# A change to a kernel

A Trainium2 kernel in raw Bass. Each change is traced through the code before it is run; then its result is given, and at the end why.

## The inputs

From the reference program:

~~~python
D_MODEL = 1024
BATCH = 1
SEQ = 512
DEPTH = 1
D_SSM = 512
SSM_GROUP = 16
N_SSM_GROUPS = D_SSM // SSM_GROUP
SSM_STATE = 64
D_ATTN = 512
HEAD_DIM = 64
N_HEADS = D_ATTN // HEAD_DIM
D_MIX = D_SSM + D_ATTN
D_IN = D_SSM + 3 * D_ATTN
MOBA_BLOCK = 256
MOBA_TOPK = 3
Q_CHUNK = 32
N_BUCKETS = 32
MAX_DISTANCE = 128
N_MEM = 256
X_HEADS = 4
X_HEAD_DIM = 128
D_X = X_HEADS * X_HEAD_DIM
D_FF = 2816
CONV_W = 3
EPS = 1e-6
NEG = -1e30
kernel_name = 'hybrid_s5_moba_memxattn_convffn'
~~~

The reference program's inputs, by name, type and shape:

~~~text
x: float32 [1, 512, 1024]
mem: float32 [1, 256, 1024]
norm_mix: float32 [1, 1024]
w_in: float32 [1, 1024, 2048]
attn_qn: float32 [1, 64]
attn_kn: float32 [1, 64]
ssm_lam_re: float32 [1, 32, 64]
ssm_lam_im: float32 [1, 32, 64]
ssm_log_step: float32 [1, 32]
ssm_b_re: float32 [1, 32, 64, 16]
ssm_b_im: float32 [1, 32, 64, 16]
ssm_c_re: float32 [1, 32, 16, 64]
ssm_c_im: float32 [1, 32, 16, 64]
ssm_d: float32 [1, 512]
ssm_w_glu: float32 [1, 512, 512]
ssm_b_glu: float32 [1, 512]
gnorm_ssm: float32 [1, 512]
gnorm_attn: float32 [1, 512]
w_out: float32 [1, 1024, 1024]
rel_bias: float32 [32, 8]
norm_xattn: float32 [1, 1024]
norm_mem: float32 [1, 1024]
x_wq: float32 [1, 1024, 512]
x_wkv: float32 [1, 1024, 1024]
x_wo: float32 [1, 512, 1024]
x_qn: float32 [1, 128]
x_kn: float32 [1, 128]
norm_ffn: float32 [1, 1024]
ffn_w_up: float32 [1, 1024, 5632]
ffn_conv_w: float32 [1, 3, 1, 5632]
ffn_conv_b: float32 [1, 5632]
ffn_w_down: float32 [1, 2816, 1024]
~~~

## The kernel

This version passes the check below. Parts that the changes do not touch are left out, as marked.

~~~python
import math
from contextlib import ExitStack
import numpy as np
import concourse.bass as bass
from concourse import mybir
T = 512
TT = T // 128
D = 1024
KD = D // 128
DS = 512
G, CG, NS = 32, 16, 64
GP = G // 2
H, HD = 8, 64
M = 256
MT = M // 128
XH, XD = 4, 128
# ... lines 17 to 26 left out
GAINS = [("norm_xattn", 8), ("norm_mem", 8), ("norm_ffn", 8), ("gnorm_ssm", 4),
         ("gnorm_attn", 4), ("ssm_d", 4), ("ssm_b_glu", 4), ("x_qn", 1), ("x_kn", 1),
# ... lines 29 to 32 left out
for _n, _k in GAINS:
    COL[_n] = _at
    _at += _k
NG = _at
U_SSM, U_Q, U_K, U_V, U_MK, U_GLU = 0, 4, 8, 12, 16, 20
U_MV, U_OUT, U_XQ, U_XO, U_UP, U_DOWN = 22, 26, 34, 38, 42, 86
U_OA = U_OUT + 4
U_END = U_DOWN + FT
MK_AT = [0, 2, 4, 6]
# ... lines 42 to 49 stand in the diff
    for y in range(384):
        dist = 255 - y
        if dist < 0:
            t[NB, y] = 1.0
            continue
        b = dist
        if dist >= half:
            b = min(half + int(math.log(dist / half) / math.log(MAXD / half) * (NB - half)), NB - 1)
        t[b, y] += 1.0
        t[NB - 1, y] -= 1.0
    return t
def layer(nc, A, out):
    f32, f32r = mybir.dt.float32, mybir.dt.float32r
    ALU, ACT, AX = mybir.AluOpType, mybir.ActivationFunctionType, mybir.AxisListType
# ... lines 64 to 67 left out
    with ctx:
        def sb(name, shape, dt=f32):
            return ctx.enter_context(nc.sbuf_tensor(name, shape, dt))
        def sem(name):
            return ctx.enter_context(nc.semaphore(name))
        wring = sb("wring", [128, 4, 2, 1024], f32r)
        xs = sb("xs", [128, 2, KD, T], f32r)
# ... lines 75 to 85 left out
        nmx = sb("nmx", [128, 48])
# ... lines 87 to 99 left out
        bias = region(0, H, 512)
# ... lines 101 to 115 left out
        pbuf = region(R0, 2, 512)
# ... lines 117 to 119 left out
        kxT = region(R0 + 5120, XH, M)
# ... lines 121 to 137 left out
        qT = region(R2, 4, T)
# ... lines 139 to 143 left out
        pb = [ctx.enter_context(nc.psum_tensor(f"pb{i}", [128, 512], f32)) for i in range(8)]
# ... lines 145 to 163 left out
        bank_free = [sem(f"bank_free{i}") for i in range(8)]
# ... lines 165 to 169 left out
        xr_ready, ssr_ready, x2r_ready = sem("xr_ready"), sem("ssr_ready"), sem("x2r_ready")
# ... lines 171 to 177 left out
        logit_ready, pv_done = sem("logit_ready"), sem("pv_done")
        conv_ready, gate_ready = sem("conv_ready"), sem("gate_ready")
        hff_ready, res_ready = sem("hff_ready"), sem("res_ready")
        uses, fills = {}, [0] * 8
        def use(bank, name):
            uses[name] = (bank, fills[bank])
            fills[bank] += 1
        def plan():
            use(4, "lam")
            for d in range(KD):
                use(d, f"x{d}")
            use(4, "xb"); use(5, "par"); use(6, "cr"); use(7, "cm"); use(6, "relb")
            for m in range(4):
                use(m, f"u{m}")
            for i in range(4):
                use(4 + i, f"m{i}")
            def sa(q):
                use(4, f"w1r{q}"); use(5, f"w1i{q}"); use(6, f"ka{q}"); use(7, f"kb{q}")
            def sbq(q):
                use(4, f"vr{q}"); use(5, f"vi{q}")
            for p in "qkv":
                for t in range(TT):
                    use(t, f"{p}{t}")
            sa(0); sbq(0); sa(1); use(6, "ye0"); use(7, "yo0"); sbq(1)
            for t in range(TT):
                use(4 + t, f"qt{t}")
            sa(2); use(6, "ye1"); use(7, "yo1"); sbq(2); sa(3); use(6, "ye2"); use(7, "yo2"); sbq(3)
            for t in range(TT):
                use(4 + t, f"kt{t}")
            use(6, "ye3"); use(7, "yo3")
            for s in range(TT * H):
                use(3 + s % 3, f"sc{s}"); use(6, f"pt{s}")
            for t in range(TT):
                use(7, f"pv{t}")
            use(0, "mk0"); use(1, "mk1")
            use(2, "z0"); use(0, "z1"); use(1, "z2"); use(2, "z3")
            use(2, "ya0"); use(2, "ss"); use(2, "bc"); use(2, "ya1")
            use(0, "mv0"); use(1, "mv1"); use(0, "kx0"); use(1, "kx1")
            for t in range(TT):
                for half in range(2):
                    use((2 * t + half) % 3, f"g{t}{half}")
                if t == 1:
                    use(2, "ya2")
            use(6, "ya3")
            for t in range(TT):
                for half in range(2):
                    use((2 * t + half) % 4, f"o{t}{half}")
                    use(4 + (2 * t + half) % 4, f"x2{t}{half}")
            for t in range(TT):
                use(t, f"qx{t}"); use(t, f"qxt{t}")
            for s in range(TT * XH):
                use(4 + s % 2, f"xs{s}"); use(6, f"xp{s}")
            for t in range(TT):
                use(7, f"xpv{t}"); use(2 * t % 4, f"xo{t}")
                for half in range(2):
                    use((2 * t + half) % 4, f"w{t}{half}")
            for t in range(TT):
                for half in range(2):
                    use(4 + (2 * t + half) % 4, f"x3{t}{half}")
            for j in range(2 * FT):
                use(j % 4, f"f{j}")
            for b in range(8):
                use(b, f"d{b}")
        plan()
        DONE = {m: f"u{m}" for m in range(4)}
        DONE.update({U_Q + 3: "q3", U_K + 3: "k3", U_V + 3: "v3", U_MK + 3: "mk1", U_MV + 3: "mv1",
                     U_GLU: "z1", U_GLU + 1: "z3", U_OUT + 1: "g30", U_OUT + 3: "g31",
                     U_OA + 1: "o30", U_OA + 3: "o31", U_XQ + 3: "qx3", U_XO + 1: "w30", U_XO + 3: "w31"})
        DONE.update({U_UP + j: f"f{j}" for j in range(2 * FT)})
        def wait_unit(eng, u, r=0):
            if u in DONE:
                bank, n = uses[DONE[u]]
                eng.wait_ge(bank_full[bank], r + (n + 1))
            else:
                eng.wait_ge(unit_used, r * 4 + sum(v not in DONE for v in range(u + 1)))
        def fill(pe, name, r=0):
            bank, n = uses[name]
            if n > 0:
                pe.wait_ge(bank_free[bank], r + n)
            return pb[bank]
        def filled(ins, name):
            ins.then_inc(bank_full[uses[name][0]], 1)
        def read(eng, name, r=0):
            bank, n = uses[name]
            eng.wait_ge(bank_full[bank], r + (n + 1))
            return pb[bank]
        def drained(ins, name):
            ins.then_inc(bank_free[uses[name][0]], 1)
        def after_drain(eng, name, r=0):
            bank, n = uses[name]
            eng.wait_ge(bank_free[bank], r + (n + 1))
        def wait_values(eng, s, heads, bank, before):
            if s % heads == heads - 1:
# ... lines 271 to 276 stand in the diff
            n = (s // H + 1) * 128
            drained(copy(ptb[:, s % 2, 0:n], read(eng, f"pt{s}")[:, 0:n]), f"pt{s}")
        def xp_evac(eng, copy, s):
            if s >= 2:
                wait_values(eng, s - 2, XH, "xpv", TT * (H - 1))
            drained(copy(ptb[:, s % 2, 0:M], read(eng, f"xp{s}")[:, 0:M]), f"xp{s}")
        def to_tokens(a):
            return a.rearrange("p (k i) -> p i k", i=L)
        w_in = A["w_in"][0].rearrange("(k p) n -> p k n", p=128)
# ... lines 286 to 292 left out
        def chunk_src(c, r=0):
# ... lines 294 to 307 left out
            if u < U_XQ:
                j, p = (u - U_OUT) // 4, (u - U_OUT) // 2 % 2
                return w_out[:, 4 * j:4 * j + 4, 512 * p:512 * p + 512]
            if u < U_XO:
                j = (u - U_XQ) // 2
                return w_xq[:, 4 * j:4 * j + 4, :]
            if u < U_UP:
                p = (u - U_XO) // 2
# ... lines 316 to 345 left out
        def unit_gain(u):
            if U_OA <= u < U_XQ:
                return COL["gnorm_attn"] + 2 * ((u - U_OA) % 2)
            if U_XQ <= u < U_XO:
                return COL["norm_xattn"] + 2 * (u - U_XQ)
            return None
        def split_hi(act, u, r=0):
            act.wait_ge(raw_in[u // 2 % 2], r * 16 + 16 * (u // 4 + 1))
            if u >= 4:
                wait_unit(act, u - 4, r)
            g = unit_gain(u)
            if g is None:
                ins = nc.scalar.activation(w_unit(u, 0), raw_unit(u), ACT.Copy)
            else:
                for k in range(2):
                    ins = nc.scalar.activation(w_unit(u, 0)[:, k, :], raw_unit(u)[:, k, :], ACT.Copy,
                                               scale=gcol[:, g + k:g + k + 1])
            ins.then_inc(hi_done, 1)
        def split_lo(dve, u, r=0):
            dve.wait_ge(hi_done, r * 4 + (u + 1))
            g = unit_gain(u)
            if g is None:
                ins = nc.vector.tensor_tensor(w_unit(u, 1), raw_unit(u), w_unit(u, 0).bitcast(f32), ALU.subtract)
            else:
                for k in range(2):
                    ins = nc.vector.scalar_tensor_tensor(
                        out=w_unit(u, 1)[:, k, :], in0=raw_unit(u)[:, k, :], scalar=gcol[:, g + k:g + k + 1],
                        in1=w_unit(u, 0)[:, k, :].bitcast(f32), op0=ALU.mult, op1=ALU.subtract)
            ins.then_inc(lo_done, 1)
# ... lines 375 to 413 left out
        def _(sync):
# ... lines 415 to 504 left out
            sync.dma_start(bias[:, :, 256:512], skew).then_inc(bias_in, 16)
# ... lines 506 to 510 left out
            for c in range(12, U_UP // 2):
                load_chunk(sync, c)
                if c == U_XQ // 2 + 1:
                    sync.wait_ge(logit_ready, TT * H)
# ... lines 515 to 529 left out
        def _(pool):
# ... lines 531 to 545 left out
            nc.gpsimd.affine_select(out=ident[:, :], in_=ident[:, :], compare_op=ALU.not_equal,
                                    fill=1.0, base=0, pattern=[[-1, 128]], channel_multiplier=1)\
# ... lines 548 to 575 left out
            def quarter(q):
                g0 = q * QP
                if q >= 1:
                    bank, n = uses[f"w1i{q - 1}"]
                    pool.wait_ge(bank_full[bank], n + 1)
# ... lines 581 to 623 left out
        def _(act):
# ... lines 625 to 629 left out
            def A_(o, i, f, **k):
                return nc.scalar.activation(o, i, f, **k)
            def inv_root(name):
# ... lines 633 to 637 left out
                A_(ev(rs, name), rt[:, 0, 0:w], ACT.Exp, scale=-0.5).then_inc(rs_ready, 1)
            def act_split(name, dst, gain=1.0):
                A_(dst, read(act, name)[:, :], ACT.Copy, scale=gain).then_inc(act_hi, 1)
# ... lines 641 to 644 left out
            A_(sp[:, 2, :], lam[:, 2 * GP:3 * GP], ACT.Exp).then_inc(stp_ready, 1)
# ... lines 646 to 648 left out
            A_(sp[:, 6, :], sp[:, 3, :], ACT.Exp, scale=float(L)).then_inc(mag_ready, 1)
            act.wait_ge(ang_ready, 1)
            A_(sp[:, 8, :], sp[:, 7, :], ACT.Sin)
            A_(sp[:, 10, :], sp[:, 9, :], ACT.Sin).then_inc(sin_ready, 1)
# ... lines 653 to 664 left out
            drained(A_(ccol[:, :, :], p[:, 64:64 + 176].rearrange("p (a b) -> p a b", a=4), ACT.Copy), "par")
            for i, name in enumerate(("cr", "cm")):
# ... lines 667 to 673 left out
                drained(ins, name)
            p = read(act, "relb")
            drained(A_(yst[0:H, 0:384], p[0:H, 0:384], ACT.Copy), "relb")
# ... lines 677 to 689 left out
            def evac(name, dst, src=lambda p: p[:, :]):
                drained(A_(dst, src(read(act, name)), ACT.Copy), name)
# ... lines 692 to 700 left out
            def y_out(q):
                if q >= 1:
                    act.wait_ge(sy_out[q - 1], 16)
                for b, n in enumerate("eo"):
                    drained(A_(yb.rearrange("p (a b k) -> p a b k", b=2, k=NC)[:, :, b, :],
                               read(act, f"y{n}{q}")[:, 0:QP * NC].rearrange("p (a k) -> p a k", a=QP), ACT.Copy),
                            f"y{n}{q}")
            def rows(name, dst):
                for t in range(TT):
                    c = EVC["x"] + t
                    drained(A_(dst[:, t, :], read(act, f"{name}{t}")[:, :], ACT.Copy, scale=rs[:, c:c + 1]), f"{name}{t}")
            split_hi(act, 8)
            split_hi(act, 9)
            weights_in(0)
            split_hi(act, 10)
            after_drain(act, "u3")
            rows("q", qk)
            split_hi(act, 11)
            weights_in(1)
            inv_root("q")
            split_hi(act, 12)
            y_out(0)
            split_hi(act, 13)
            weights_in(2)
            split_hi(act, 14)
# ... lines 726 to 729 left out
            split_hi(act, 15)
            weights_in(3)
            inv_root("k")
            split_hi(act, 16)
            y_out(2)
            split_hi(act, 17)
            split_hi(act, 18)
            y_out(3)
            def gelu(q):
                act.wait_ge(zz_ready, q + 1)
                A_(uT[:, q, :], uT[:, q, :], ACT.Gelu_apprx_tanh).then_inc(gelu_ready, 1)
# ... lines 741 to 743 left out
            split_hi(act, 19)
            def tile_hi(name, dst):
                A_(dst, read(act, name)[:, :].rearrange("p (a n) -> p a n", a=4), ACT.Copy).then_inc(act_hi, 1)
            def ya_hi(t):
                tile_hi(f"ya{t}", xs[:, 0, 4:8, t * 128:(t + 1) * 128])
# ... lines 749 to 751 left out
            def probabilities(s):
# ... lines 753 to 756 left out
                act.wait_ge(logit_ready, s + 1)
                drained(A_(pbuf[:, s % 2, 0:n], p[:, 0:n], ACT.Exp, scale=-1.0, bias=nmx[:, s:s + 1],
                           accum_out=lsum[:, s:s + 1]), f"sc{s}")
            probabilities(0)
            for s in range(TT * H):
                if s % 2 == 1:
                    pt_evac(act, lambda o, i: A_(o, i, ACT.Copy), s - 1)
                if s + 1 < TT * H:
                    probabilities(s + 1)
                if s in SPLIT_AT:
                    split_hi(act, SPLIT_AT[s])
# ... lines 768 to 772 left out
                if s - 1 in GLU_AT:
                    m = GLU_AT.index(s - 1)
                    if m == 0:
                        act.wait_ge(hb_ready, 1)
                    drained(A_(sg[:, m, :], read(act, f"z{m}")[:, :], ACT.Tanh, scale=0.5, bias=hbglu[:, m:m + 1]), f"z{m}")
                if s - 3 in GLU_AT:
                    c = GLU_AT.index(s - 3)
                    act.wait_ge(y2_ready, c + 1)
                    A_(sg[:, c, :], uT[:, c, :], ACT.Square).then_inc(ysq_ready, 1)
                if s in YA_AT:
                    ya_square(YA_AT.index(s))
                if s - 1 in YA_AT:
                    ya_hi(YA_AT.index(s - 1))
                if s == 20:
                    evac("mv0", xv[:, 0, :])
                    evac("mv1", xv[:, 1, :])
                if s == 22:
                    for i in range(2):
                        drained(A_(kxT[:, 2 * i:2 * i + 2, :].rearrange("p h m -> p (h m)"), read(act, f"kx{i}")[:, :],
                                   ACT.Copy, scale=gcol[:, COL["x_kn"]:COL["x_kn"] + 1]), f"kx{i}")
                if s in (20, 21):
                    for c in (2 * (s - 20), 2 * (s - 20) + 1):
                        act.wait_ge(y3_ready, c + 1)
# ... lines 796 to 802 stand in the diff
            ya_hi(TT - 1)
            def x_hi(name, t):
                for half in range(2):
                    tile_hi(f"{name}{t}{half}", xs[:, 0, 4 * half:4 * half + 4, t * 128:(t + 1) * 128])
            def h_square(name, last_add, event, i, t):
                after_drain(act, f"{last_add}{t}1")
                row_square(act, event, i, hres[:, t, :])
            for t in range(TT):
                if t == TT - 1:
                    split_hi(act, U_XQ)
                    split_hi(act, U_XQ + 1)
                h_square("x2", "o", "x2", t, t)
                if t >= 1:
                    x_hi("x2", t - 1)
            split_hi(act, U_XQ + 2)
            split_hi(act, U_XQ + 3)
            x_hi("x2", TT - 1)
            act.wait_ge(x2r_ready, 1)
            def qx_rows(t):
                c = EVC["x2"] + t
                drained(A_(qk[:, t, :], read(act, f"qx{t}")[:, :], ACT.Copy, scale=rs[:, c:c + 1]), f"qx{t}")
            def xo_hi(t):
# ... lines 825 to 845 stand in the diff
            xo_hi(TT - 1)
            x_hi("x3", 0)
            split_hi(act, U_UP)
            x_hi("x3", 1)
            split_hi(act, U_UP + 1)
            h_square("x3", "w", "x32", 0, 2)
            split_hi(act, U_UP + 2)
            split_hi(act, U_UP + 3)
            h_square("x3", "w", "x33", 0, 3)
            x_hi("x3", 2)
            x_hi("x3", 3)
            def up_round(i, first=False, split=None):
                for j in range(4):
                    p = read(act, f"f{j}", i)
                    if not first:
                        act.wait_ge(hff_ready, i * 2 + (j % 2 - 1))
                    tap, shift = (ccol_flat[:, bass.ds(i * 2 + (c * 2 * FT + j % 2 + FT * (j // 2)), 1)] for c in (2, 3))
                    A_(cv[:, j, :], p[:, :], ACT.Identity, scale=tap, bias=shift).then_inc(conv_ready, 1)
                    split_next(act, split_hi, i, j)
                    if j < 2:
                        after_drain(act, f"f{j}", i)
                        A_(cv[:, j, :], cv[:, j, :], ACT.Silu).then_inc(gate_ready, 1)
            def down_hi(n, r=0):
# ... lines 869 to 871 left out
                A_(bs[:, 0, n % 4 * 512:n % 4 * 512 + 512], hff_flat[:, bass.ds(r * (4 * T) + n * T, T)], ACT.Copy)\
# ... lines 873 to 879 left out
            with act.Fori(0, FT // 4 - 1) as r:
                for n in range(4, 8):
                    split_hi(act, U_DOWN + n, r)
                    down_hi(n, r)
            for n in range(FT // 4 * 4, FT):
                split_hi(act, U_DOWN + n)
                down_hi(n)
        @block.vector
        def _(dve):
# ... lines 889 to 893 left out
            V = nc.vector
            def tt(o, a, b, op):
                return V.tensor_tensor(o, a, b, op)
            def ts(o, a, s1, s2, o1, o2):
                return V.tensor_scalar(o, a, s1, s2, o1, o2)
            def stt(o, a, s1, b, o1, o2):
                return V.scalar_tensor_tensor(out=o, in0=a, scalar=s1, in1=b, op0=o1, op1=o2)
# ... lines 901 to 907 left out
            def root(name, ready=None):
                w = EV[EVN[name]][1]
                if EVN[name] < EVN["mk"]:
                    dve.wait_ge(rs_ready, EVN[name] + 1)
                else:
                    dve.wait_ge(pow_ready, EVN[name] - EVN["mk"] + 1)
                r, t = ev(rs, name), rt[:, 1, 0:w]
                link(tt(t, r, r, ALU.mult))
                link(tt(t, t, ev(ms, name), ALU.mult))
                link(ts(t, t, -0.5, 1.5, ALU.mult, ALU.add))
                last = tt(r, r, t, ALU.mult)
                if ready is None:
                    link(last)
                else:
                    last.then_inc(ready, 1)
            def scale_rows(name, dst, src, tiles):
                for t in range(tiles):
                    c = EVC[name] + t
                    V.tensor_scalar_mul(dst[:, t, :], src[:, t, :], rs[:, c:c + 1]).then_inc(xn_ready, 1)
            def head_event(name, src, tiles, heads, pre):
                for t in tiles:
# ... lines 929 to 933 left out
                    link(V.reduce_sum(sq[:, c:c + heads], sqr.rearrange("p (h n) -> p h n", h=heads), AX.X))
                mean_sq(name)
            def head_rows(name, src, tiles, heads, width):
                root(name)
# ... lines 938 to 942 left out
            V.memset(ones[:, :], 1.0).then_inc(ones_ok, 1)
            V.memset(relb[NB:NB + 1, :], NEG).then_inc(relb_ok, 1)
            dve.wait_ge(par_in, 64)
            V.tensor_copy(prow[:, 2, :].rearrange("p (b n) -> p b n", b=2),
                          lsrow[:, :].unsqueeze(2).to_broadcast([GP, 2, NS])).then_inc(step_row, 1)
            p = read(dve, "lam")
            drained(V.tensor_copy(lam[:, :], p[:, 0:3 * GP + KD]), "lam")
# ... lines 950 to 952 left out
            link(V.tensor_scalar_min(c(11), lam[:, 0:GP], -1e-4))
# ... lines 954 to 961 left out
            link(V.tensor_scalar_sub(c(12), c(12), MAGIC))
# ... lines 963 to 999 left out
            for d in range(KD):
                g = lam[:, 3 * GP + d:3 * GP + d + 1]
                p = read(dve, f"x{d}")
                drained(lo_of(p[:, :], xs[:, 0, d, :], xs[:, 1, d, :], g), f"x{d}")
# ... lines 1004 to 1011 left out
            drained(V.tensor_copy(xbc, p[:, :]), "xb")
            after_drain(dve, "xb")
            by_step = lambda a: a.rearrange("p (k i) -> p i k", i=L)
            def u_evac(m):
                p = read(dve, f"u{m}")
                drained(tt(uT[:, m, :].rearrange("p (i k) -> p i k", i=L), by_step(p[:, :]), by_step(xbc), ALU.mult),
# ... lines 1018 to 1027 left out
            V.tensor_scalar_mul(hbglu[:, :], gcol[:, b:b + 4], 0.5).then_inc(hb_ready, 1)
# ... lines 1029 to 1032 left out
            for i in range(4):
# ... lines 1034 to 1039 left out
                drained(ins, f"m{i}")
            def weights_in(q):
                if q >= 2:
                    read(dve, f"vr{q - 2}")
                drained(V.tensor_copy(w1[:, q % 2, 0, :], read(dve, f"w1r{q}")[:, :]), f"w1r{q}")
            def scan(q):
# ... lines 1046 to 1057 left out
                drained(tt(t[3], vr, si, ALU.mult), f"vr{q}")
                tt(t[1], vi, si, ALU.mult)
                drained(tt(t[2], vi, co, ALU.mult), f"vi{q}")
# ... lines 1061 to 1079 left out
            def transposed(pre, dst, gain, scale, tiles=range(TT)):
                for t in tiles:
                    p = read(dve, f"{pre}{t}")
                    drained(ts(dst[:, :, t * 128:(t + 1) * 128], p[:, :].rearrange("p (a b) -> p a b", a=4),
                               gcol[:, COL[gain]:COL[gain] + 1], scale, ALU.mult, ALU.mult), f"{pre}{t}")
            split_lo(dve, 8)
            split_lo(dve, 9)
            weights_in(0)
            split_lo(dve, 10)
            scan(0)
            head_event("q", qk, range(TT), H, "q")
            split_lo(dve, 11)
            weights_in(1)
            head_rows("q", qk, range(TT), H, HD)
            split_lo(dve, 12)
            scan(1)
            split_lo(dve, 13)
            transposed("qt", qT, "attn_qn", HD ** -0.5)
            weights_in(2)
            skip_in(0)
            split_lo(dve, 14)
            scan(2)
            head_event("k", qk, range(TT), H, "k")
            split_lo(dve, 15)
# ... lines 1104 to 1106 left out
            split_lo(dve, 16)
            scan(3)
            split_lo(dve, 17)
            transposed("kt", kT, "attn_kn", 1.0)
            skip_in(2)
            split_lo(dve, 18)
            V.memset(bias[:, :, 0:256], 0.0).then_inc(far_zero, 1)
            split_lo(dve, 19)
            dve.wait_ge(far_zero, 1)
            dve.wait_ge(bias_in, 16)
            def normalise(bank, l0, heads, width, t):
                p = read(dve, bank)
                link(V.reciprocal(rl[:, 0:heads], lsum[:, l0:l0 + heads]))
                drained(tt(yrow[:, t, :].rearrange("p (h n) -> p h n", h=heads),
                           p[:, :].rearrange("p (h n) -> p h n", h=heads),
                           rl[:, 0:heads].unsqueeze(2).to_broadcast([128, heads, width]), ALU.mult), bank)
                after_drain(dve, bank)
            def tile_lo(name, hi, lo, last=True):
                ins = lo_of(read(dve, name)[:, :].rearrange("p (a n) -> p a n", a=4), hi, lo)
                drained(ins, name)
            def ya_lo(t):
                at = slice(t * 128, (t + 1) * 128)
                tile_lo(f"ya{t}", xs[:, 0, 4:8, at], xs[:, 1, 4:8, at])
            def residual(name, t, half, factor=1.0):
                o = hres[:, t, half * 512:(half + 1) * 512]
                drained(stt(o, read(dve, name)[:, :], factor, o, ALU.mult, ALU.add), name)
            def logits(s):
                h, n = s % H, (s // H + 1) * 128
                p = read(dve, f"sc{s}")
                V.tensor_tensor_reduce(out=p[:, 0:n], in0=p[:, 0:n], in1=bias[:, h, 512 - n:512], scale=-1.0,
                                       scalar=3.0e38, op0=ALU.add, op1=ALU.min,
                                       accum_out=nmx[:, s:s + 1]).then_inc(logit_ready, 1)
            logits(0)
            for s in range(TT * H):
# ... lines 1141 to 1145 left out
                if s >= 2 and s % 2 == 0:
                    pt_evac(dve, V.tensor_copy, s - 1)
                if s - 1 in SPLIT_AT:
                    split_lo(dve, SPLIT_AT[s - 1])
                if s == 4:
                    skip_in(3)
                if s == 8:
                    head_event("mk", mkrow, range(MT), XH, "mk")
                if s == 10:
                    head_rows("mk", mkrow, range(MT), XH, XD)
                if s - 1 in YA_AT:
                    ya_lo(YA_AT.index(s - 1))
                if s - 2 in GLU_AT:
                    m = GLU_AT.index(s - 2)
# ... lines 1160 to 1162 left out
                if s == 16:
                    p = read(dve, "ss")
                    drained(V.tensor_copy(ev(sq, "ss"), p[:, 0:TT]), "ss")
                    after_drain(dve, "ss")
                    mean_sq("ss")
                if s == 17:
                    root("ss", ssr_ready)
# ... lines 1170 to 1173 left out
                if s in (21, 22):
                    for cc in (2 * (s - 21), 2 * (s - 21) + 1):
                        g = gcol[:, COL["gnorm_ssm"] + cc:COL["gnorm_ssm"] + cc + 1]
                        dve.wait_ge(y3_ready, cc + 1)
                        ins = lo_of(uT[:, cc, :].rearrange("p (i k) -> p i k", i=L), to_tokens(xs[:, 0, cc, :]),
                                    to_tokens(xs[:, 1, cc, :]), g)
                        if cc == 3:
                            drained(ins, "bc")
                if s == 23:
                    dve.wait_ge(h_in, 16 * TT)
                for n in range(2 * TT):
# ... lines 1185 to 1191 stand in the diff
            residual("g31", TT - 1, 1)
            split_lo(dve, U_OA + 3)
            ya_lo(TT - 1)
            dve.wait_ge(sq_done, TT + MT + TT)
            mean_sq("ya")
            root("ya")
            def x_lo(name, t):
                for half in range(2):
                    at = (slice(4 * half, 4 * half + 4), slice(t * 128, (t + 1) * 128))
                    tile_lo(f"{name}{t}{half}", xs[:, 0, at[0], at[1]], xs[:, 1, at[0], at[1]])
            for half in range(2):
                for t in range(TT):
                    after_drain(dve, f"g{t}{half}")
# ... lines 1205 to 1213 stand in the diff
            dve.wait_ge(sq_done, TT + MT + TT + TT)
            mean_sq("x2")
            split_lo(dve, U_XQ + 3)
            x_lo("x2", TT - 1)
            root("x2", x2r_ready)
            def qx_event(t):
                head_event(f"qx{t}", qk, [t], XH, "qx")
            def qx_rows(t):
                head_rows(f"qx{t}", qk, [t], XH, XD)
            def xo_lo(t):
                v = [bs[:, i, :].rearrange("p (a n) -> p a n", a=4)[:, :, t * 128:(t + 1) * 128] for i in range(2)]
                tile_lo(f"xo{t}", v[0], v[1])
            def w_residual(t):
                for half in range(2):
                    if t == 0:
                        after_drain(dve, f"o{t}{half}")
                    residual(f"w{t}{half}", t, half)
            def x3_mean(t):
                dve.wait_ge(sq_done, 3 * TT + MT + t + 1)
                mean_sq(f"x3{t}")
            def x3_rows(t):
                root(f"x3{t}")
                if t == 0:
                    dve.wait_ge(gffn_in, 16)
                c = EVC[f"x3{t}"]
                stt(x3row[:, t % 2, :], hres[:, t, :], rs[:, c:c + 1], gffn, ALU.mult, ALU.mult).then_inc(xn_ready, 1)
            qx_event(0)
            qx_rows(0)
# ... lines 1242 to 1276 stand in the diff
            x3_rows(1)
            x_lo("x3", 0)
            split_lo(dve, U_UP)
            w_residual(2)
            x_lo("x3", 1)
            split_lo(dve, U_UP + 1)
            x3_mean(2)
            split_lo(dve, U_UP + 2)
            x3_rows(2)
            split_lo(dve, U_UP + 3)
            w_residual(3)
            x3_mean(3)
            x3_rows(3)
            x_lo("x3", 2)
            x_lo("x3", 3)
            before_up = n_step[0]
            def up_round(i):
                for j in range(4):
                    p = read(dve, f"f{j}", i)
                    dve.wait_ge(conv_ready, i * 4 + (j + 1))
                    o = cv[:, j, :]
                    tap = [ccol_flat[:, bass.ds(i * 2 + (c * 2 * FT + j % 2 + FT * (j // 2)), 1)] for c in (0, 1)]
                    stt(o[:, 1:], p[:, 0:T - 1], tap[1], o[:, 1:], ALU.mult, ALU.add).then_inc(dve_step, 1)
                    dve.wait_ge(dve_step, i * 4 + (before_up + j + 1))
                    drained(stt(o[:, 2:], p[:, 0:T - 2], tap[0], o[:, 2:], ALU.mult, ALU.add), f"f{j}")
                    split_next(dve, split_lo, i, j)
# ... lines 1303 to 1308 left out
            def down_lo(n, r=0):
                at = slice(n % 4 * 512, n % 4 * 512 + 512)
# ... lines 1311 to 1318 left out
            with dve.Fori(0, FT // 4 - 1) as r:
                for n in range(4, 8):
                    split_lo(dve, U_DOWN + n, r)
                    down_lo(n, r)
            for n in range(FT // 4 * 4, FT):
                split_lo(dve, U_DOWN + n)
# ... lines 1325 to 1330 left out
        def _(pe):
            def mm(o, l, r, start=True, stop=True):
                return nc.tensor.matmul(o, l, r, start=start, stop=stop)
            def tr(o, i):
                return nc.tensor.transpose(o, i, ident[0:i.shape[0], 0:i.shape[0]])
            def used(ins, u):
                if u in DONE:
                    filled(ins, DONE[u])
                else:
                    ins.then_inc(unit_used, 1)
            def cols_unit(u, kts, xhi, bank_names):
                pe.wait_ge(lo_done, u + 1)
                wh, wl = w_unit(u, 0), w_unit(u, 1)
                for i, name in enumerate(bank_names):
                    p = fill(pe, name)
                    for k in range(kts):
                        at = slice(i * 128, (i + 1) * 128)
                        last = mm3(p[:, :], wh[:, k, at], wl[:, k, at], xhi(0, k), xhi(1, k), k == 0, k == kts - 1)
                    filled(last, name)
            def rows_unit(u, u0, units, act_tile, tiles, names):
                pe.wait_ge(lo_done, u + 1)
                j = u - u0
                for t in range(tiles):
                    if j == 0:
                        fill(pe, names[t])
                    p = pb[uses[names[t]][0]]
# ... lines 1357 to 1360 left out
                    if j == units - 1:
                        filled(last, names[t])
                if j < units - 1:
                    last.then_inc(unit_used, 1)
            x_tile = lambda part, k, t: xs[:, part, k, t * 128:(t + 1) * 128]
            m_tile = lambda part, k, t: bs[:, part, k * M + t * 128:k * M + (t + 1) * 128]
# ... lines 1367 to 1373 left out
            p = fill(pe, "lam")
            for i in range(3):
                tr(p[:, i * GP:(i + 1) * GP], prow[:, i, :])
            filled(tr(p[:, 3 * GP:3 * GP + KD], nrow[:, :]), "lam")
            for t in range(TT):
                pe.wait_ge(x_in[t], 16)
                for d in range(KD):
                    p = fill(pe, f"x{d}") if t == 0 else pb[d]
                    last = tr(p[:, t * 128:(t + 1) * 128], xr[:, t, d * 128:(d + 1) * 128])
                    if t == TT - 1:
                        filled(last, f"x{d}")
            pe.wait_ge(lo_done, 1)
            p = fill(pe, "u0")
            for d in range(KD):
                after_drain(pe, f"x{d}")
                last = mm3(p[:, :], w_unit(0, 0)[:, d, :], w_unit(0, 1)[:, d, :], xs[:, 0, d, :], xs[:, 1, d, :],
                           d == 0, d == KD - 1)
            filled(last, "u0")
            def u_unit(m):
                cols_unit(U_SSM + m, KD, lambda part, k: xs[:, part, k, :], [f"u{m}"])
            def token_factors(name, event):
                p = fill(pe, name)
# ... lines 1396 to 1520 left out
            def values(s, heads, width, pt, bank, tiles, v):
                t, h = s // heads, s % heads
                after_drain(pe, f"{pt}{s}")
                p = fill(pe, f"{bank}{t}") if h == 0 else pb[uses[f"{bank}{t}"][0]]
                for a in range(tiles):
                    last = mm(p[:, h * width:(h + 1) * width], ptb[:, s % 2, a * 128:(a + 1) * 128],
                              v[:, a, h * width:(h + 1) * width], a == 0, a == tiles - 1)
                if h == heads - 1:
                    filled(last, f"{bank}{t}")
# ... lines 1530 to 1536 left out
            def glu_tile(m):
                u, at = U_GLU + m // 2, slice(m % 2 * 128, m % 2 * 128 + 128)
                pe.wait_ge(lo_done, u + 1)
                p = fill(pe, f"z{m}")
                for k in range(4):
                    last = mm3(p[:, :], w_unit(u, 0)[:, k, at], w_unit(u, 1)[:, k, at], xs[:, 0, 4 + k, :],
                               xs[:, 1, 4 + k, :], k == 0, k == 3)
                filled(last, f"z{m}")
            def piece(t, i, u0, units, act_tile, name):
# ... lines 1546 to 1548 left out
                p = fill(pe, name(t, half)) if j == 0 else pb[uses[name(t, half)][0]]
# ... lines 1550 to 1553 left out
                if j == units - 1:
                    filled(last, name(t, half))
# ... lines 1556 to 1559 left out
            def tile_transposes(name, src):
                p = fill(pe, name)
                for a in range(4):
                    last = tr(p[:, a * 128:(a + 1) * 128], src[:, a * 128:(a + 1) * 128])
                filled(last, name)
# ... lines 1565 to 1569 left out
            for s in range(TT * H):
                if s + 2 < TT * H:
                    scores(s + 2)
                if s in MK_AT:
                    rows_unit(U_MK + MK_AT.index(s), U_MK, 4, m_tile, MT, names("mk", MT))
                if s in GLU_AT:
                    if s == GLU_AT[0]:
                        pe.wait_ge(glu_in, NQ)
                    glu_tile(GLU_AT.index(s))
                if s in MV_AT:
                    rows_unit(U_MV + MV_AT.index(s), U_MV, 4, m_tile, MT, names("mv", MT))
# ... lines 1581 to 1588 left out
                if s in YA_AT:
                    ya_transposes(YA_AT.index(s))
                if s == 15:
                    pe.wait_ge(ones_ok, 1)
                    pe.wait_ge(ysq_ready, 4)
                    p = fill(pe, "ss")
                    for t in range(TT):
                        for c in range(4):
                            last = mm(p[:, t:t + 1], sg[:, c, t * 128:(t + 1) * 128], ones[:, 0:1], c == 0, c == 3)
                    filled(last, "ss")
                if s == 21:
                    pe.wait_ge(xn_ready, NMK)
                    for i in range(2):
                        p = fill(pe, f"kx{i}")
                        for h in range(2):
                            for t in range(MT):
                                last = tr(p[:, h * M + t * 128:h * M + (t + 1) * 128],
                                          mkrow[:, t, (2 * i + h) * XD:(2 * i + h + 1) * XD])
                        filled(last, f"kx{i}")
# ... lines 1608 to 1611 left out
            def out_piece(t, i):
                piece(t, i, U_OA, 2, lambda part, k, t: x_tile(part, 4 + k, t), lambda t, half: f"o{t}{half}")
            def xq_piece(t, i):
                piece(t, i, U_XQ, 4, x_tile, lambda t, half: f"qx{t}")
            def xo_piece(t, i):
                piece(t, i, U_XO, 2, o_tile, lambda t, half: f"w{t}{half}")
# ... lines 1618 to 1620 left out
            def x2_transposes(t):
                after_drain(pe, f"o{t}0")
                after_drain(pe, f"o{t}1")
                h_transposes("x2", t, hres[:, t, :])
            for t in range(TT):
                if t == 1:
                    ya_transposes(TT - 1)
                after_drain(pe, f"ya{t}")
                for i in range(4):
# ... lines 1630 to 1636 stand in the diff
            for t in range(2):
# ... lines 1638 to 1643 stand in the diff
            def x_scores(s):
# ... lines 1645 to 1652 stand in the diff
            def x3_transposes(t):
                pe.wait_ge(xn_ready, NMK + TT + t + 1)
                h_transposes("x3", t, x3row[:, t % 2, :])
            after_drain(pe, "kx0")
            after_drain(pe, "kx1")
            after_drain(pe, "mv0")
            after_drain(pe, "mv1")
            qx_transposes(0)
            x2_ready(2)
# ... lines 1662 to 1672 stand in the diff
                    xq_piece((s + 2) // XH + 2, (s + 2) % XH)
                elif s >= 2 * XH:
                    if s % XH == 0:
                        after_drain(pe, f"xo{s // XH - 2}")
                    xo_piece(s // XH - 2, s % XH)
                prob_transposes("xp", "xs", s, MT)
                if s >= 1:
                    values(s - 1, XH, XD, "xp", "xpv", MT, xv)
                if s in (6, 10, 14):
                    xo_transposes((s - 6) // 4)
            values(TT * XH - 1, XH, XD, "xp", "xpv", MT, xv)
# ... lines 1684 to 1693 left out
            def up_half(k, half):
                u, at = U_UP + k, slice(half * 256, half * 256 + 256)
                if half == 0:
                    pe.wait_ge(lo_done, u + 1)
                    fill(pe, f"f{k}")
                p = pb[uses[f"f{k}"][0]]
                for kk in range(KD):
                    last = mm3(p[:, at], w_unit(u, 0)[:, kk, :], w_unit(u, 1)[:, kk, :], xs[:, 0, kk, at],
                               xs[:, 1, kk, at], kk == 0, kk == KD - 1)
                if half == 1:
                    filled(last, f"f{k}")
            for half in range(2):
                for t in (2 * half, 2 * half + 1):
                    after_drain(pe, f"x3{t}0")
                    after_drain(pe, f"x3{t}1")
# ... lines 1709 to 1712 left out
            with pe.Fori(1, FT // 2) as i:
                for j in range(4):
                    pe.wait_ge(lo_done, i * 4 + (U_UP + j + 1))
                    p = fill(pe, f"f{j}", i)
                    for kk in range(KD):
                        last = mm3(p[:, :], w_unit(U_UP + j, 0)[:, kk, :], w_unit(U_UP + j, 1)[:, kk, :],
                                   xs[:, 0, kk, :], xs[:, 1, kk, :], kk == 0, kk == KD - 1)
                    filled(last, f"f{j}")
            def down_unit(n, r=0):
# ... lines 1722 to 1724 left out
                for b in range(8):
                    t, half = b // 2, b % 2
                    p = fill(pe, f"d{b}") if n == 0 else pb[b]
                    at = slice(n % 4 * 512 + t * 128, n % 4 * 512 + (t + 1) * 128)
                    cols = slice(half * 512, (half + 1) * 512)
                    last = mm3(p[:, :], bs[:, 0, at], bs[:, 1, at], w_unit(u, 0)[:, 0, cols], w_unit(u, 1)[:, 0, cols],
                               n == 0, n == FT - 1)
                    if n == FT - 1:
                        filled(last, f"d{b}")
# ... lines 1734 to 1740 left out
INPUTS = ["x", "mem", "norm_mix", "w_in", "attn_qn", "attn_kn", "ssm_lam_re", "ssm_lam_im", "ssm_log_step",
          "ssm_b_re", "ssm_b_im", "ssm_c_re", "ssm_c_im", "ssm_d", "ssm_w_glu", "ssm_b_glu", "gnorm_ssm",
          "gnorm_attn", "w_out", "rel_bias", "norm_xattn", "norm_mem", "x_wq", "x_wkv", "x_wo", "x_qn",
# ... lines 1744 to 1759 left out
~~~

## The check

Each version is built for the chip and then run in the instruction-level simulator with its race detector on. The run must end, and the outputs must be finite and agree with the reference within bounds. A version can fail by a data race, a semaphore race, a deadlock, NaN or inf, wrong values, a read of memory that it has not written, or a refusal by the build. The simulator fills memory that was never written with NaN and refuses most reads of bytes that still belong to an earlier tile. The race detector takes semaphore waits and drains, with what follows from them, as order. Queue order serves between TensorE's matmuls and transposes, except in the row-tile case below; on another engine it does not order a compute instruction's write after an earlier compute instruction's read, whatever the distance. It also counts as data races, when nothing orders them, two engines on one PSUM bank and 32-partition quadrant, reads included; two matmuls from different row tiles of one tiling mode into one bank and quadrant; and two Pool instructions in which different Q7 cores both read or both write the same 16 partitions, the cores being counted from each operand's start partition. A wait on an engine's compute instruction covers its earlier compute instructions. Most reads of SBUF or PSUM bytes last written under another tensor's name are refused, padding included.

## Change 1, to the kernel above

~~~diff
--- before.py
+++ after.py
@@ -42,8 +42,9 @@
 GLU_AT = [8, 9, 10, 11]
 MV_AT = [12, 14, 16, 19]
 SOUT_AT = [23, 23, 24, 24, 25, 25, 26, 26, 27, 27, 28, 28, 29, 30, 31, 31]
-SPLIT_AT = {2: 20, 4: 21, 6: 22, 8: 23, 11: 24, 13: 25, 15: 26, 17: 27, 19: 28, 21: 29, 31: 30}
-YA_AT = [12, 22, 26]
+SPLIT_AT = {2: 20, 4: 21, 6: 22, 8: 23, 11: 24, 13: 25, 15: 26, 17: 27, 19: 28, 21: 29, 30: 30, 31: 31}
+YA_AT = [12, 23, 26]
+XO_AT = [4, 6, 7, 8]
 def bucket_table():
     t = np.zeros((NB + 1, 384), np.float32)
     half = NB // 2
@@ -271,6 +272,8 @@
                 read(eng, f"{bank}{s // heads}")
             else:
                 eng.wait_ge(pv_done, before + s + 1 - s // heads)
+        def x_half(s):
+            return slice(s // 2 % 2 * M, s // 2 % 2 * M + M)
         def pt_evac(eng, copy, s):
             if s >= 2:
                 wait_values(eng, s - 2, H, "pv", 0)
@@ -796,7 +799,6 @@
                         g = COL["gnorm_ssm"] + c
                         A_(to_tokens(xs[:, 0, c, :]), uT[:, c, :].rearrange("p (i k) -> p i k", i=L),
                            ACT.Copy, scale=gcol[:, g:g + 1]).then_inc(act_hi, 1)
-            split_hi(act, U_OA + 1)
             split_hi(act, U_OA + 2)
             ya_square(TT - 1)
             split_hi(act, U_OA + 3)
@@ -825,21 +827,25 @@
                 tile_hi(f"xo{t}", bs[:, 0, :].rearrange("p (a n) -> p a n", a=4)[:, :, t * 128:(t + 1) * 128])
             qx_rows(0)
             qx_rows(1)
-            for s in range(TT * XH):
+            def x_probabilities(s):
                 if s >= 2:
                     read(act, f"xp{s - 2}")
                 p = read(act, f"xs{s}")
                 act.wait_ge(logit_ready, TT * H + s + 1)
-                drained(A_(pbuf[:, s % 2, 0:M], p[:, 0:M], ACT.Exp, bias=nmx[:, 32 + s:33 + s],
+                drained(A_(pbuf[:, s % 2, 0:M], p[:, x_half(s)], ACT.Exp, bias=nmx[:, 32 + s:33 + s],
                            accum_out=lsum[:, 32 + s:33 + s]), f"xs{s}")
+            x_probabilities(0)
+            for s in range(TT * XH):
                 if s % 2 == 1:
                     xp_evac(act, lambda o, i: A_(o, i, ACT.Copy), s - 1)
-                if s in (4, 8):
-                    qx_rows(1 + s // 4)
-                if 6 <= s < 10:
-                    split_hi(act, U_XO + s - 6)
+                if s + 1 < TT * XH:
+                    x_probabilities(s + 1)
+                if s in (2, 6):
+                    qx_rows(2 + s // 6)
                 if s in (7, 11, 15):
                     xo_hi((s - 7) // 4)
+                if s in XO_AT:
+                    split_hi(act, U_XO + XO_AT.index(s))
                 if s == 13:
                     h_square("x3", "w", "x30", 0, 0)
             h_square("x3", "w", "x31", 0, 1)
@@ -1185,7 +1191,6 @@
                     if s == SOUT_AT[2 * n + 1] + 1:
                         residual(f"g{n // 2}{n % 2}", n // 2, n % 2)
             pt_evac(dve, V.tensor_copy, TT * H - 1)
-            split_lo(dve, U_OA)
             split_lo(dve, U_OA + 1)
             normalise(f"pv{TT - 1}", H * (TT - 1), H, HD, TT - 1)
             split_lo(dve, U_OA + 2)
@@ -1205,9 +1210,11 @@
             for t in range(TT):
                 for half in range(2):
                     c = EVC["ya"] + t
-                    if t == TT - 1:
-                        split_lo(dve, U_XQ + half)
+                    if t == TT - 1 and half == 0:
+                        split_lo(dve, U_XQ)
                     residual(f"o{t}{half}", t, half, rs[:, c:c + 1])
+                if t == TT - 1:
+                    split_lo(dve, U_XQ + 1)
                 if t >= 1:
                     x_lo("x2", t - 1)
             split_lo(dve, U_XQ + 2)
@@ -1242,35 +1249,36 @@
             qx_event(1)
             transposed("qxt", qT, "x_qn", XD ** -0.5, [0])
             qx_rows(1)
+            def row_max(s):
+                p = read(dve, f"xs{s}")
+                V.tensor_reduce(nmx[:, 32 + s:33 + s], p[:, x_half(s)], AX.X, ALU.max, negate=True)\
+                    .then_inc(logit_ready, 1)
+            row_max(0)
             for s in range(TT * XH):
-                p = read(dve, f"xs{s}")
-                V.tensor_reduce(nmx[:, 32 + s:33 + s], p[:, 0:M], AX.X, ALU.max, negate=True)\
-                    .then_inc(logit_ready, 1)
+                if s + 1 < TT * XH:
+                    row_max(s + 1)
                 if s in (5, 9, 13):
                     t = (s - 5) // 4
                     normalise(f"xpv{t}", 32 + XH * t, XH, XD, t)
                 if s >= 2 and s % 2 == 0:
                     xp_evac(dve, V.tensor_copy, s - 1)
-                if s == 2:
-                    transposed("qxt", qT, "x_qn", XD ** -0.5, [1])
+                if s in (1, 5, 9):
+                    transposed("qxt", qT, "x_qn", XD ** -0.5, [1 + s // 4])
+                if s in (3, 7):
+                    qx_event(2 + s // 4)
                 if s in (4, 8):
-                    qx_event(1 + s // 4)
-                if s in (5, 9):
                     qx_rows(1 + s // 4)
-                if s in (6, 10):
-                    transposed("qxt", qT, "x_qn", XD ** -0.5, [1 + s // 4])
-                if 7 <= s < 11:
-                    split_lo(dve, U_XO + s - 7)
                 if s in (7, 11, 15):
                     xo_lo((s - 7) // 4)
+                if s - 1 in XO_AT:
+                    split_lo(dve, U_XO + XO_AT.index(s - 1))
                 if s == 13:
                     w_residual(0)
                 if s == 14:
                     x3_mean(0)
-                if s == 15:
-                    x3_rows(0)
             xp_evac(dve, V.tensor_copy, TT * XH - 1)
             normalise(f"xpv{TT - 1}", 32 + XH * (TT - 1), XH, XD, TT - 1)
+            x3_rows(0)
             w_residual(1)
             x3_mean(1)
             xo_lo(TT - 1)
@@ -1630,7 +1638,6 @@
                     out_piece(t, i)
                 if t >= 1:
                     x2_transposes(t - 1)
-            x2_transposes(TT - 1)
             def x2_ready(t):
                 after_drain(pe, f"x2{t}0")
                 after_drain(pe, f"x2{t}1")
@@ -1638,6 +1645,8 @@
                 x2_ready(t)
                 for i in range(4):
                     xq_piece(t, i)
+                if t == 0:
+                    x2_transposes(TT - 1)
             def qx_transposes(t):
                 pe.wait_ge(xn_ready, NMK + t + 1)
                 tile_transposes(f"qxt{t}", qk[:, t, :])
@@ -1645,8 +1654,9 @@
                 t, h = s // XH, s % XH
                 if h == 0:
                     after_drain(pe, f"qxt{t}")
-                p = fill(pe, f"xs{s}")
-                filled(mm(p[:, 0:M], qT[:, h, t * 128:(t + 1) * 128], kxT[:, h, :]), f"xs{s}")
+                bank, n = uses[f"xs{s}"]
+                pe.wait_ge(bank_free[bank], n - 1 if s >= 2 else n)
+                filled(mm(pb[bank][:, x_half(s)], qT[:, h, t * 128:(t + 1) * 128], kxT[:, h, :]), f"xs{s}")
             def xo_transposes(t):
                 after_drain(pe, f"xpv{t}")
                 tile_transposes(f"xo{t}", yrow[:, t, :])
@@ -1662,11 +1672,12 @@
             xq_piece(2, 0)
             xq_piece(2, 1)
             x_scores(0)
+            x_scores(1)
             for s in range(TT * XH):
-                if s in (1, 6, 10):
-                    qx_transposes({1: 1, 6: 2, 10: 3}[s])
-                if s + 1 < TT * XH:
-                    x_scores(s + 1)
+                if s in (1, 5, 9):
+                    qx_transposes(1 + s // 4)
+                if s + 2 < TT * XH:
+                    x_scores(s + 2)
                 if s < 2 * XH - 2:
                     if s == 2:
                         x2_ready(3)
~~~

### Trace

1. Hunks, in order.
- `SPLIT_AT`: unit 30 moves to s=30 and unit 31 (`U_OA + 1`) enters at s=31. `YA_AT` moves ya1 from 22 to 23. `XO_AT` is new.
- `x_half(s)`: columns 0:256 or 256:512 of a bank, chosen by `s // 2 % 2`.
- ACT tail: `split_hi(act, U_OA + 1)` is removed.
- ACT cross attention: `x_probabilities` runs one ahead and reads `p[:, x_half(s)]`. `qx_rows` moves to s=2 and 6, and the XO splits move to 4, 6, 7, 8.
- DVE tail: `split_lo(dve, U_OA)` is removed, and the U_XQ+1 split moves later.
- DVE cross attention: `row_max` runs one ahead. The qxt, qx_event and XO work moves, and `x3_rows(0)` goes after the loop.
- PE: `x2_transposes(TT - 1)` moves after the `xq_piece(0, ·)` calls.
- PE `x_scores`: `fill` is replaced by a wait on `bank_free[bank]` at `n - 1` for s >= 2, and the matmul writes `pb[bank][:, x_half(s)]`.
- PE loop: `x_scores(1)` goes up front, then `x_scores(s + 2)` per trip. `qx_transposes` moves to s=1, 5, 9.

2. Unit splits 30 and 31. ACT does `split_hi(30)` at s=30, and DVE does `split_lo(30)` at s=31 through `s - 1 in SPLIT_AT`. ACT does unit 31 at s=31, and DVE does it after the loop with `split_lo(dve, U_OA + 1)`. Each unit is split once on each engine and in ascending order, so `hi_done >= u + 1` keeps its meaning. For unit 31, ACT waits on unit 27, `DONE` "g30". `pt_evac(30)` comes before that split in trip 31, and `probabilities(31)` was issued in trip 30, so PE has what those two supply. The piece lines of the PE loop are left out. The printed lines show no cycle.

3. ya1 at 23. ACT takes `ya_hi` at s=24 and DVE takes `ya_lo` at s=24. Bank 2's planned order is bc, ya1, g10. bc is drained at DVE s=22, and g10 belongs to pieces 4 and 5 of `SOUT_AT` (trip 25). The order holds as far as printed.

4. x230 and x231 lie in banks 6 and 7, whereas `xq_piece(0, i)` writes qx0 in bank 0 and of the x2 tiles needs only tile 0's, through `x2_ready(0)`. `x2_ready(3)` is still at s=2, later on PE. ACT's `x_hi("x2", 3)` and DVE's `x_lo("x2", 3)` come after splits of U_XQ+2 and +3, which wait for units 32 and 33. Those units are used by the earlier out pieces. This does not block.

5. `x_scores`: may the matmul for xs2 start while xs0 is still being read? The plan says `use(4 + s % 2, f"xs{s}")`, so xs0, xs2, xs4 are successive fills of bank 4 and xs1, xs3, xs5 of bank 5. Let xs0's fill number in bank 4 be n0. `x_scores(0)` waits `bank_free[4] >= n0`. xs2 has n = n0+1, and its wait is `n - 1` = n0. That value was already met before xs0 was written, so it says nothing about xs0.

6. PE between the two. `x_scores(0)`, then `x_scores(1)` (bank 5), then trip s=0: `s in (1, 5, 9)` is false, and `x_scores(2)` has h=2, so there is no `after_drain` on qxt. Only `prob_transposes("xp", "xs", 0, MT)`, later in the trip, could wait for xs0's probabilities. Hence nothing on PE between the writes of xs0 and xs2 waits for a reader of xs0.

7. The readers. DVE's `row_max(0)` does `read(dve, "xs0")`, i.e. `bank_full[4] >= n0 + 1`, then `tensor_reduce` over `p[:, 0:256]` on 128 partitions. ACT's `x_probabilities(0)` waits for `logit_ready` and reads the same half, then increments `bank_free[4]`. PE meanwhile writes columns 256:512 of bank 4 on the same four quadrants.

8. Do disjoint halves help? The bytes differ: xs0 is at 0:256 and xs2 at 256:512. The Trainium skill's PSUM page puts the hazard at bank × 32-partition quadrant, not at the address, and reports TensorE writing against a VectorE or ScalarE access at disjoint columns raising `PSUM_COLLISION`. The check counts the same pair as a data race, so the half split does not close it.

9. Middle trip s=6: `x_scores(8)` has h=0 and waits for qxt2, which DVE transposes in its trip 5 after `row_max(6)`. That may order row_max(6), but ACT's Exp of xs6 in bank 4 stays open: the `n - 1` wait covers only xs4's drain. Trip s=4, writing xs6 against xs4, has h=2 and no such help. Last case s=13: xs15 against xs13 in bank 5 is the same.

10. A second pair: with xs2 filled early, DVE's `row_max(2)` (trip 1) waits only for `bank_full[4]`. ACT may still be in the Exp of xs0 in bank 4. DVE's printed trip-0 lines wait for nothing from that Exp. This is a further DVE/ACT conflict on one bank.

11. `has_written` bits: each score matmul is a single start-and-stop write, so clearing the bank's bits leaves xs0's data. Values would stay right.

12. Remaining moves, for a deadlock met earlier. `xq_piece(2, 3)` is issued in trip 1, ACT `qx_rows(2)` at s=2, DVE event at 3 and rows at 4, PE transposes at 5, DVE transposed at 5, `x_scores(8)` at 6. The t=3 chain runs 5, 6, 7, 8, 9, 10. XO splits at 4, 6, 7, 8 wait for units 34 to 37, used by the `xq_piece(3, ·)` calls of trips 2 to 5. First use is `xo_piece(0, 0)` at s=8, with unit 38 ready. `x3_rows(0)` still precedes `x3_rows(1)`, so the `xn_ready` counts keep their order. No cycle appears.

13. Weighing. The bank 4 conflict between PE's xs2 matmul and the reads of xs0 is unordered on every schedule, since no semaphore links them, and it recurs through the loop. It comes ahead of the DVE/ACT pair of step 10. No build refusal, hang or uninitialised read is seen before it. The forecast is a data race reported on a PSUM bank in the cross-attention scores.

Verdict before the run: it fails with a data race (chance of passing: 4 in 100).

### Result

The version failed with a data race.

~~~text
PsumBankConflict: PSUM bank conflict (core 0): DVE READ(pb4) and the earlier PE WRITE(pb4) both use PSUM bank 4, partitions 0-31, and nothing orders them: the earlier instruction is PE instruction #1411 and engine DVE is only synchronized with PE instructions through #1409.
Prior Instruction I-4647 :  PE Matmult wait:S[bank_free4]>=27 out=[dt.float32@pb4_set+256:[[512, 128], [1, 256]]] in=[dt.float32@F_set+9728:[[26752, 128], [1, 256]], dt.float32@F_set+23680:[[26752, 128], [1, 128]]] start_tensor_calc=True stop_tensor_calc=True tile_size=(128, 128) tile_position=(0, 0)  update:S[bank_full4]++1
Current Instruction I-2347 : DVE TensorReduce wait:S[bank_full4]>=28 out=[dt.float32@nmx_set+32:[[48, 128], [1, 1]]] in=[dt.float32@pb4_set:[[512, 128], [1, 256]]] op=AluOpType.max axis=AxisListType.X negate=True  update:S[logit_ready]++1
~~~

## Trying a fix

Steps 5 to 8 found this fault. The prior instruction is PE's xs2 matmul into `pb4` columns 256:512, waiting `bank_free4` >= 27; the current one is DVE's `row_max(0)` on columns 0:256, waiting `bank_full4` >= 28. The repair waits for xs{s-2}'s drain, which also closes step 10's pair.

~~~diff
--- before.py
+++ after.py
@@ -1655,7 +1655,6 @@
                 if h == 0:
                     after_drain(pe, f"qxt{t}")
-                bank, n = uses[f"xs{s}"]
-                pe.wait_ge(bank_free[bank], n - 1 if s >= 2 else n)
-                filled(mm(pb[bank][:, x_half(s)], qT[:, h, t * 128:(t + 1) * 128], kxT[:, h, :]), f"xs{s}")
+                p = fill(pe, f"xs{s}")
+                filled(mm(p[:, x_half(s)], qT[:, h, t * 128:(t + 1) * 128], kxT[:, h, :]), f"xs{s}")
             def xo_transposes(t):
                 after_drain(pe, f"xpv{t}")
~~~

`fill` makes xs2 wait for `bank_free4` >= 28, the drain by the Exp of xs0, which itself follows `row_max(0)`; every later pair is alike. The new risk is a cycle, as PE trip s now waits for Exp s before its pieces. ACT issues that Exp in trip s - 1, needing only PE work of earlier trips, so none is seen. The moved qx, XO and x3 work keeps its order; left-out tail lines could still hide a second fault. Chance of passing: 87 in 100.

The patched version passed the check.

The pass confirms that one `fill` wait orders the xs writes and their readers, and that no cycle appears. It cures the fault; the patched version was not run on a chip. It gives up writing xs{s+2} while xs{s} is still being read, so `x_half` has lost its purpose and could go. The forecast's "ACT issues that Exp in trip s - 1" fails for s = 0: `x_probabilities(0)` stands before the loop.

## Why change 1 failed

Two engines on one PSUM bank and 32-partition quadrant need an order, whichever columns they touch; the stated check and the Trainium skill's PSUM page both say so. Before the change `fill` supplied it: a matmul waited until the bank's previous fill was drained, and that drain is the Exp, which itself follows the row maximum. A chip would be harmed if the accesses overlap in time: the page reports `PSUM_COLLISION` and wrong data for colliding reads, even at disjoint columns.

The trace in hindsight. The forecast was right. Step 5 decided it, with the already met `n - 1` wait; steps 7 and 8 named the reader and the bank rule. Step 11's "Values would stay right" is false for a chip: cleared bits do leave the data, but the PSUM page says that colliding reads mostly get wrong data. Step 6's remark on `prob_transposes` rests on left-out lines, though that call comes after `x_scores(2)` and does not affect the finding. Steps 2 to 4 and 12 rest partly on left-out lines; the pass of the patched version, which keeps those moves, bears out their finding of no cycle. Step 10's DVE/ACT pair was not reported; in the patched version the next matmul in a bank waits for the Exp that drains it, and the row maximum waits for that matmul.

To carry over. When a change splits a PSUM bank into halves and relaxes the wait on `bank_free`, check every read or write of the other half by ScalarE and VectorE: two engines on one bank and quadrant still need an order, even at disjoint columns and even when both only read.
